# A change to a kernel

A Trainium2 kernel in Tile. Each change is traced through the code before it is run; then its result is given, and at the end why.

## The inputs

From the reference program:

~~~python
D_MODEL = 1024
BATCH = 1
SEQ = 256
DEPTH = 2
CHUNK = 64
Q_BLOCK = 128
NORM_EPS = 1e-6
RWKV_HEADS = 8
RWKV_HEAD_DIM = 64
RWKV_WIDTH = RWKV_HEADS * RWKV_HEAD_DIM
DECAY_LORA = 64
ICLR_LORA = 64
GATE_LORA = 128
DECAY_SCALE = math.exp(-0.5)
LNX_EPS = 64e-5
MLA_HEADS = 8
Q_LORA = 384
KV_LORA = 256
QK_NOPE = 64
QK_ROPE = 32
V_HEAD = 64
ROPE_THETA = 10000.0
D_FF = 2816
N_EXPERTS = 8
TOP_K = 2
D_FF_EXPERT = 3584
N_DENSE = (DEPTH + 1) // 2
N_MOE = DEPTH // 2
SHIFT_SIZES = (RWKV_WIDTH, RWKV_WIDTH, RWKV_WIDTH, DECAY_LORA, ICLR_LORA, GATE_LORA)
REST_SIZES = (Q_LORA, KV_LORA, QK_ROPE, D_MODEL, D_MODEL)
SHIFT_WIDTH = sum(SHIFT_SIZES)
IN_WIDTH = SHIFT_WIDTH + sum(REST_SIZES)
HEAD_DIM = 64
A_HEADS = 8
IDX_HEADS = 4
IDX_DIM = 64
TOPK_MAX = 256
B_HEADS = 4
B_VDIM = 2 * HEAD_DIM
D_A = A_HEADS * HEAD_DIM
D_B = B_HEADS * B_VDIM
FFN_HIDDEN = -(-8 * D_MODEL // (3 * 256)) * 256
EPS = 1e-6
DENSE_Q_BLOCK = 128
SPARSE_Q_BLOCK = 32
POS_OFFSET_MAX = 4096
def setup_inputs(seed=0):
    out = dict(first_inputs(seed))
    for name, value in second_inputs(seed + 1).items():
        if name != "x":
            out[name + "_2"] = value
    return out
def setup_inputs(seed=0):
    import zlib
    import numpy as np
    out = dict(_drawn_inputs(seed))
    spreads = {}
    factors = {'a0': 3.275,
     'k_k': 4.222,
     'lnx_g': 3.534,
     'lnx_b': 4.752,
     'q_norm': 7.506,
     'kv_norm': 3.501,
     'router_b': 3.096,
     'a_q_norm_2': 8.0,
     'a_k_norm_2': 8.0,
     'idx_k_norm_2': 3.684,
     'b_q_norm_2': 4.416,
     'b_k_norm_2': 4.991,
     'b_subln_2': 3.488}
    for name, (base, spread) in spreads.items():
        noise = np.random.default_rng([zlib.crc32(name.encode()), seed]).standard_normal(out[name].shape)
        drawn = base * np.exp(spread * noise) if base else spread * noise
        out[name] = __import__('jax').numpy.asarray(drawn.astype(out[name].dtype))
    for name, factor in factors.items():
        out[name] = (out[name] * factor).astype(out[name].dtype)
    return out
~~~

## The kernel

This version passes the check below. Parts that the changes do not touch are left out, as marked.

~~~python
import math
from collections import namedtuple
from contextlib import ExitStack, contextmanager
from functools import partial
import numpy as np
import concourse.bass as bass
import concourse.tile as tile
from concourse import mybir
from concourse._compat import with_exitstack
F32 = mybir.dt.float32
F32R = mybir.dt.float32r
BF16 = mybir.dt.bfloat16
I32 = mybir.dt.int32
AF = mybir.ActivationFunctionType
OP = mybir.AluOpType
AX = mybir.AxisListType
PSUM = bass.MemoryType.PSUM
D = 1024
T = 256
DECAY_SCALE = math.exp(-0.5)
LNX_EPS = 64e-5
BANKS = {"mix1": (2, 3, 3), "moe": (2, 4, 2)}
# ... lines 23 to 28 stand in the diff
_COLS = []
def _col_layout():
    off, n = {}, 0
    for l in range(2):
        for name, k in (("tshift_mu", 14), ("w0", 4), ("a0", 4), ("k_k", 4), ("k_a", 4), ("r_k", 4),
                        ("lnx_g", 4), ("lnx_b", 4), ("norm_mix", 8), ("norm_ffn", 8), ("q_norm", 3),
# ... lines 35 to 44 left out
class Prog:
    def __init__(self, tc, I, out, ctx, dbg=None):
        self.tc, self.nc, self.I, self.out, self.ctx = tc, tc.nc, I, out, ctx
        self.dbg = dbg or (lambda *a: None)
        p = lambda name, bufs, **k: ctx.enter_context(tc.tile_pool(name=name, bufs=bufs, **k))
        self.cp = p("const", 1)
        self.sm = p("small", 4)
        self.dram = p("dram", 2, space=bass.MemoryType.DRAM)
        self.gatep = p("gate", 2)
        self.ada_pools = ctx.enter_context(ExitStack())
        self.awp = self.ada_pools.enter_context(tc.tile_pool(name="awp", bufs=3))
        self.accp = self.ada_pools.enter_context(tc.tile_pool(name="acc", bufs=1))
# ... lines 57 to 59 left out
        self.queue = [(p, l, j) for l in range(2) for j in range(2) for p in ("norm", "gate")]
        self.done, self.upto, self.running = set(), None, None
# ... lines 62 to 65 left out
    def phase(self, **bufs):
        old = dict(self.pools)
        with ExitStack() as ctx:
            for tag, n in bufs.items():
                self.pools[tag] = ctx.enter_context(self.tc.tile_pool(name=tag, bufs=n))
            yield
        self.pools = old
    @contextmanager
    def weights(self, unit, raw, hi, lo):
        with ExitStack() as ctx:
            self.unit = unit
            self.ring = [ctx.enter_context(self.tc.tile_pool(name=n, bufs=b))
                         for n, b in (("wraw", raw), ("whi", hi), ("wlo", lo))]
            yield
    @contextmanager
    def banks(self, a=3, b=3, c=2):
        with ExitStack() as ctx:
            self.pa, self.pb, self.pc = [ctx.enter_context(self.tc.tile_pool(name=n, bufs=k, space=PSUM))
                                         for n, k in (("pa", a), ("pb", b), ("pc", c))]
            yield
    def tl(self, tag, shape, name, dt=F32):
        return self.pools[tag].tile(shape, dt, name=name, tag=tag)
    def ps(self, pool=None):
        return (pool or self.pb).tile([128, 512], F32, name="psx", tag="ps")
    def fill(self):
        if self.running is None:
            if not self.queue or self.upto is None or self.upto in self.done:
                return
            self.running = self.queue.pop(0)
            self.steps = self.modulate(*self.running)
        if next(self.steps, True):
            self.done.add(self.running)
            self.running = None
    def need(self, key):
        if not self.done and self.running is None:
            self.queue = self.queue[self.queue.index(key):]
        upto, self.upto = self.upto, key
        while key not in self.done:
            self.fill()
        self.upto = upto
    def consts(self):
        nc, cp, I = self.nc, self.cp, self.I
        self.cols = self.const("cols", nc.scalar)
        self.x = cp.tile([128, 2, D], F32, name="x")
        self.silu_c = cp.tile([128, 8], F32, name="silu_c")
        nc.scalar.activation(self.silu_c, self.col("c"), AF.Silu)
        self.ident = self.const("k_ident", nc.scalar)
# ... lines 113 to 123 left out
        self.cos = self.rows = None
# ... lines 125 to 129 left out
    def masks(self):
        nc, cp, const = self.nc, self.cp, self.const
        self.identb = cp.tile([128, 128], BF16, name="identb")
        nc.vector.tensor_copy(self.identb, self.ident)
# ... lines 134 to 138 left out
        self.id64 = const("k_id64")
        self.sel_id = self.id64[:, None, :].to_broadcast([128, 8, 64])
# ... lines 141 to 147 left out
    def ropes(self):
        nc, cp, I = self.nc, self.cp, self.I
        if self.cos is not None:
            return
        with self.phase(e1=4):
            self.angles()
    def angles(self):
        nc, cp, I = self.nc, self.cp, self.I
        freq = self.sm.tile([128, 48], F32, name="freq", bufs=1)
# ... lines 157 to 159 left out
        pi = self.sm.tile([128, 2, 2], I32, name="pi", bufs=1)
        for i, name in enumerate(("positions", "positions_2")):
            nc.scalar.dma_start(pi[:, i], I[name].rearrange("(t p) -> p t", p=128))
        pf = self.sm.tile([128, 2, 2], F32, name="pf", bufs=1)
# ... lines 164 to 169 left out
        big = 12582912.0
        nc.vector.tensor_scalar(n, ang, 1.0 / (2 * math.pi), big, op0=OP.mult, op1=OP.add)
        nc.vector.tensor_scalar(n, n, big, None, op0=OP.subtract)
# ... lines 173 to 184 left out
    def wload(self, w, k0, nk, c0, n):
        nc = self.nc
        raw, hi, lo = [p.tile([128, self.unit], dt, name="w", tag="w")[:, :nk * n]
                       for p, dt in zip(self.ring, (F32, F32R, F32R))]
        r = lambda t: t.rearrange("p (k n) -> p k n", k=nk)
        nc.sync.dma_start(r(raw), w[k0 * 128:(k0 + nk) * 128, c0:c0 + n].rearrange("(k p) n -> p k n", p=128))
        with ExitStack() as after:
            if self.behind:
                after.enter_context(self.tc.issue_after(self.behind.pop()))
            nc.scalar.activation(hi, raw, AF.Copy)
            nc.vector.tensor_sub(lo, raw, hi.bitcast(F32))
        self.due += self.rate
        while self.due >= 1:
            self.due -= 1
            self.fill()
        return r(hi), r(lo)
    def three(self, o, a, b, first, last, **k):
        mm = self.nc.tensor.matmul
        mm(o, a[0], b[0], start=first, stop=False, **k)
        mm(o, a[0], b[1], start=False, stop=False, **k)
        mm(o, a[1], b[0], start=False, stop=last, **k)
    def product(self, o, a, b, first, last):
        if len(a) == 2:
            return self.three(o, a, b, first, last)
        self.nc.tensor.matmul(o, a[0], b[0], start=first, stop=False)
        self.nc.tensor.matmul(o, a[0], b[1], start=False, stop=last)
    def gemm_m(self, *a, **k):
        for _ in self.gemm_steps(*a, **k):
            pass
    def gemm_steps(self, x, w, kt, c0, n, evac, join=1):
        xh, xl = x
        ps = [self.ps(self.pa) for t in range(2)]
        step = min(kt, self.unit // n)
        loads = [(k0, min(step, kt - k0)) for k0 in range(0, kt, step)]
        for g in [loads[i:i + 1] for i in range(len(loads) - join)] + [loads[-join:]]:
            ws = [self.wload(w, k0, nk, c0, n) for k0, nk in g]
            for t in range(2):
                ts = slice(t * 128, t * 128 + 128)
                for (k0, nk), (wh, wl) in zip(g, ws):
                    for k in range(nk):
                        kk = k0 + k
                        h, l = xh[kk // 4][:, kk % 4, ts], xl[kk // 4][:, kk % 4, ts]
                        o = ps[t][:, :n]
                        self.three(o, (h, l), (wh[:, k], wl[:, k]), kk == 0, kk == kt - 1)
# ... lines 229 to 231 left out
    def gemm_s(self, x, w, c0, evac, pool=None):
        nc = self.nc
        xh, xl = x
        ps = self.ps(pool or self.pa)
        step = self.unit // 256
        for k0 in range(0, 8, step):
            wh, wl = self.wload(w, k0, step, c0, 256)
            for c in range(2):
                o = ps[:, c * T:c * T + T]
                cs = slice(c * 128, c * 128 + 128)
                for k in range(step):
                    kk = k0 + k
                    h, l = xh[kk // 4][:, kk % 4], xl[kk // 4][:, kk % 4]
                    self.three(o, (wh[:, k, cs], wl[:, k, cs]), (h, l), kk == 0 and c == 0, kk == 7,
# ... lines 246 to 251 left out
    def split(self, hi, lo, src, scale=1.0):
        nc = self.nc
        nc.scalar.activation(hi, src, AF.Copy, scale=scale)
        if scale == 1.0:
            nc.vector.tensor_sub(lo, src, hi.bitcast(F32))
        else:
            nc.vector.scalar_tensor_tensor(lo, src, scale, hi.bitcast(F32), op0=OP.mult, op1=OP.subtract)
    def split_T(self, x, t, src, nk, k0=0, scale=1.0):
        nc = self.nc
        ts = slice(t * 128, t * 128 + 128)
        for h in range(0, nk, 4):
            m = min(4, nk - h)
            ps = self.ps()
            for k in range(m):
                nc.tensor.transpose(ps[:, k * 128:k * 128 + 128], src[:, (h + k) * 128:(h + k) * 128 + 128], self.ident)
            i = (k0 + h) // 4
            self.split(x[0][i][:, :m, ts], x[1][i][:, :m, ts],
                       ps[:, :m * 128].rearrange("p (k n) -> p k n", k=m), scale)
    def modulate(self, part, l, j):
        nc, I = self.nc, self.I
        w = I["ada_w"][l * 2 + j].rearrange("(k p) n -> p k n", p=128)
        if part == "norm":
            m = self.sm.tile([128, 24], F32, name="adac", bufs=2)
        else:
            gate = self.gatep.tile([128, D], F32, name="gate")
        both, late = "aw" in self.pools, None
        for c0 in (0, D, 512, D + 512) if part == "norm" else (2 * D, 2 * D + 512):
            a = self.pools.get("ac", self.accp).tile([128, 512], F32, name="acc")
            pr = self.ps(self.pc) if both else None
            if part == "gate" and c0 == 2 * D:
                nc.sync.dma_start(gate, I["ada_b"][l * 2 + j:l * 2 + j + 1, 2 * D:].to_broadcast([128, D]))
            nk = 2 if both else 1
            for k0 in range(0, 8, nk):
                rv = self.pools.get("aw", self.awp).tile([128, nk, 512], F32, name="aw")
                nc.sync.dma_start(rv, w[:, k0:k0 + nk, c0:c0 + 512])
# ... lines 287 to 294 left out
                if k0 == 2 and late:
                    late()
                    late = None
                if k0 in (0, 2, 4) if both else k0 in (1, 3, 5):
                    yield
            def close(c0=c0, a=a, pr=None):
                ps = self.ps(self.pa)
                if part == "norm":
                    sl = slice(c0 // 128, c0 // 128 + 4)
                    for k in range(4):
                        ks = slice(k * 128, k * 128 + 128)
# ... lines 306 to 308 left out
                    nc.vector.tensor_tensor(m[:, sl], ps[:, :4], self.col("ada_b", l, j)[:, sl], op=OP.add)
                    if c0 >= D:
                        gs = slice(sl.start - 8, sl.stop - 8)
                        norm = self.col("norm_ffn" if j else "norm_mix", l)
                        nc.vector.scalar_tensor_tensor(m[:, 16:][:, gs], m[:, sl], 1.0, norm[:, gs], op0=OP.add, op1=OP.mult)
                else:
                    hs = slice(c0 - 2 * D, c0 - 2 * D + 512)
                    nc.tensor.matmul(ps, self.ones, a, start=True, stop=True)
                    nc.vector.tensor_tensor(gate[:, hs], gate[:, hs], ps, op=OP.add)
            if both:
                ar = self.tl("ar", [1, 512], "arow")
                nc.scalar.activation(ar, pr[:1], AF.Copy)
                late = partial(close, pr=ar)
            else:
                close()
            if c0 not in (D + 512, 2 * D + 512):
                yield
        if late:
            late()
# ... lines 328 to 347 left out
    def square(self, t, n):
        j = self.sm.tile([128, 512], BF16, name="junk", bufs=1)
        ns = slice(n * 512, n * 512 + 512)
# ... lines 351 to 372 left out
    def row(self, w):
        g = self.gatep.tile([128, D], F32, name="gate")
# ... lines 375 to 377 left out
        ps = self.ps(pool)
# ... lines 379 to 382 left out
    def normed_T(self, r, h, t, pool=None):
        nc = self.nc
        x = self.x[:, t, h * 512:h * 512 + 512]
        xs = self.tl("j2", [128, 512], "xs")
# ... lines 387 to 429 left out
    def tanh_gate(self, w, c0, h, tag="tg", steps=False):
# ... lines 431 to 438 left out
    def gated(self, m, g, x, w, mx=None):
        nc = self.nc
        for n in range(2):
            ns = slice(n * 512, n * 512 + 512)
# ... lines 443 to 461 left out
    def ahead(self, g):
        x = self.pair(8, "hn", "h")
        def half(t, n):
            ns, ts = slice(n * 512, n * 512 + 512), slice(t * 128, t * 128 + 128)
            xs = self.tl("xs", [128, 512], "xg")
# ... lines 467 to 479 left out
    def mix1(self, l):
        I = self.I
        w_in = I["w_in"][l]
        with self.weights(1024, 3, 2, 2):
# ... lines 484 to 486 left out
            with self.phase(h=4, o=2, rp=7, t2=2, tg=2):
# ... lines 488 to 493 left out
                with self.phase(co=1, rk=1, el=3, e1=10, s4=2, zb=3, s2=2, m4=4, m3=4, m2=4, mk=1, m1=3):
                    o = self.pair(4, "o", "o")
                    first, rest = self.rwkv(l, w_in, h)
# ... lines 497 to 537 left out
    def rwkv(self, l, w_in, h):
        nc, I = self.nc, self.I
# ... lines 540 to 574 left out
        for c in range(4):
            cs = slice(c * 128, c * 128 + 128)
# ... lines 577 to 620 left out
    def rwkv_rest(self, l, w_in, h, AR, KB, KB2, k, wc, wag, gup):
# ... lines 622 to 624 left out
        for x, c0 in ((r, 0), (v, 1024)):
# ... lines 626 to 628 left out
        for c in range(4):
            cs = slice(c * 128, c * 128 + 128)
            nc.gpsimd.tensor_tensor(k[:, c], k[:, c], r[:, c], op=OP.mult)
            nc.gpsimd.tensor_tensor(AR[c][:, :, 1], AR[c][:, :, 1], v64(r[:, c]), op=OP.mult)
        for c in range(0, 4, 2):
            pq = self.ps(self.pc)
            for i in range(2):
                cs = slice((c + i) * 128, (c + i) * 128 + 128)
# ... lines 637 to 639 left out
    def rwkv_chain(self, l, TT, AR, KB, KB2, kr, v, gt, wc):
# ... lines 641 to 649 left out
        def gram(ch):
            G = self.tl("c4", [128, 8, 128], "gm")
            for e in range(2):
                p0 = 64 * e
                pg = self.ps(self.pc)
# ... lines 655 to 661 left out
        def values(ch):
            pt = self.ps(self.pc)
# ... lines 664 to 671 left out
        for ch in range(4):
# ... lines 673 to 681 left out
            Z = self.tl("c2", [128, 8, 64], "z")
# ... lines 683 to 687 left out
            if ch < 3:
# ... lines 689 to 694 left out
                for e in range(2):
                    es = slice(64 * e, 64 * e + 64)
# ... lines 697 to 731 left out
    def carried(self, KB2, wc, ch):
# ... lines 733 to 737 left out
        pt = self.ps(self.pc)
# ... lines 739 to 743 left out
    def group_norm(self, l, t, ys, bv, gt, y):
# ... lines 745 to 756 left out
        pt = self.ps(self.pc)
# ... lines 758 to 767 left out
    def solve(self, AR, KB):
# ... lines 769 to 771 left out
        NT = self.tl("s4", [128, 2, 8, 64], "nt")
# ... lines 773 to 807 left out
        halves = (slice(0, 64), slice(64, 128))
        Z = [self.tl("zb", [128, 8, 128], "zb") for i in range(3)]
# ... lines 810 to 819 left out
        def rest(beside):
# ... lines 821 to 831 left out
            H = []
            for i in range(2):
                inverse(Dm[:, i], i, nx[0])
                blocks(Z[2], Dm[:, i])
                p1, p2 = times(Z[i], Dm[:, i]), times(Z[2], NT[:, i])
# ... lines 837 to 841 left out
            for step in range(2):
                for i in range(2):
                    p3 = times(Z[i], H[i])
# ... lines 845 to 855 left out
    def softmax_pv(self, t, score, scale, v, vw, mask, out):
# ... lines 857 to 863 left out
        for j in range(8 // g):
# ... lines 865 to 870 left out
            sl = slice(hs[0], hs[-1] + 1, 2)
# ... lines 872 to 876 left out
            P = self.tl("m2", [128, 512], "P")
# ... lines 878 to 880 left out
            pt = self.ps()
            for i in range(4):
                nc.tensor.transpose(pt[:, i * 128:i * 128 + 128], P[:, i * 128:i * 128 + 128], self.ident)
            PT = self.tl("m2", [128, 512], "PT")
# ... lines 885 to 905 left out
        nc, I = self.nc, self.I
# ... lines 907 to 934 left out
        for c0 in range(0, 768, 256):
# ... lines 936 to 1000 left out
    def ffn(self, h, w1, c1, w3, c3, w2, evac, r=None):
        nc = self.nc
        rows = lambda a: a.rearrange("p (c s) -> p c s", c=2)
        rb = None if r is None else r[:, None, :].to_broadcast([128, 2, T])
        a = self.pair(22, "a", "a4")
        for f in range(11):
            sl = [None]
# ... lines 1008 to 1024 left out
            self.gemm_s(h, w3, c3 + f * 256, ev3)
        for n in range(2):
            self.gemm_m(a, w2, 22, n * 512, 512, lambda t, ps: evac(t, n, ps), join=JF if n else 1)
    def ffn1(self):
        I = self.I
        def evac(*a):
            self.need(("gate", 0, 1))
            self.add_gated(self.gates[0, 1])(*a)
        with self.weights(1024, 4, 4, 4):
# ... lines 1034 to 1036 left out
            with self.phase(h=4, a4=12, f2=6, mu=2):
                h = self.norm_pair(*self.ada[0, 1])
                self.ffn(h, I["ffn_w1"][0], 0, I["ffn_w3"][0], 0, I["ffn_w2"][0], evac)
    def block2(self):
        I = self.I
        if self.rows is None:
# ... lines 1043 to 1046 left out
        with self.weights(1024, 4, 4, 4), self.phase(h=4, tab=2, tn=6):
# ... lines 1048 to 1056 left out
    def open_rows(self):
        self.row_pools = self.ctx.enter_context(ExitStack())
        self.rows = self.row_pools.enter_context(self.tc.tile_pool(name="rows", bufs=2, side="right"))
    def gains(self):
        nc, I = self.nc, self.I
        self.gf, self.gg = [self.rows.tile([128, D], F32, name="gain", tag="row") for i in range(2)]
        for g, w in ((self.gf, I["norm_final"]), (self.gg, I["attn_norm_2"][0])):
            nc.scalar.dma_start(g, w[None].to_broadcast([128, D]))
        nc.gpsimd.tensor_tensor(self.gg, self.gg, self.gf, op=OP.mult)
    def enter(self):
        nc = self.nc
        r = self.sm.tile([128, 4], F32, name="rstd", bufs=2)
        s1 = self.sm.tile([128, 2], F32, name="ss1", bufs=1)
        with self.phase(xs=4):
# ... lines 1071 to 1082 left out
            nc.vector.tensor_scalar(r[:, :2], s1, 1.0 / D, 1e-6, op0=OP.mult, op1=OP.add)
            nc.vector.tensor_tensor(r[:, 2:], self.ss[:, 0], self.ss[:, 1], op=OP.add)
            nc.vector.tensor_scalar(r[:, 2:], r[:, 2:], 1.0 / D, None, op0=OP.mult)
# ... lines 1086 to 1090 left out
    def ffn2(self, l, h, r, norm):
        I, nc = self.I, self.nc
        with self.phase(a4=12, f2=6, rr=1, xs=3):
            rr = self.tl("rr", [128, T], "rr")
            ps = self.ps()
            for t in range(2):
                d = self.tl("xs", [128, 128], "rd")
                nc.vector.tensor_scalar(d, self.ident, r[:, t:t + 1], None, op0=OP.mult)
                nc.tensor.matmul(ps[:, t * 128:t * 128 + 128], self.ones, d, start=True, stop=True)
            nc.scalar.copy(rr, ps[:, :T])
            x = half = None
            if norm is not None:
                x, half = self.ahead(self.row(norm))
# ... lines 1104 to 1106 left out
        nc, I = self.nc, self.I
# ... lines 1108 to 1151 left out
    def heads_T(self, dst, src, t):
        ps = self.ps()
        for c in range(4):
            self.nc.tensor.transpose(ps[:, c * 128:c * 128 + 128], src[:, c * 128:c * 128 + 128], self.ident)
        self.copy2(dst[:, :, t * 128:t * 128 + 128], ps.rearrange("p (c n) -> p c n", c=4))
    def mix2(self, l, h, r, tab, norm):
        nc, I = self.nc, self.I
        w = I["w_in_2"][l]
        with self.phase(qk=6, y4=4, m2=6, n2=11, n1=7, sb=2, tg=4, gb=2, mg=2, mu=2, xs=2):
            bias = self.index(l, w, h, r, tab)
            def qk(c0, name, rq=None):
# ... lines 1163 to 1174 left out
                self.gemm_m(h, w, 8, c0, 512, evac)
                return dst
            def vals(c0):
                v = self.tl("qk", [128, 2, 512], "v2")
                self.gemm_m(h, w, 8, c0, 512, lambda t, ps: self.copy2(v[:, t], ps, r[:, t:t + 1]))
                return v
            def gates(n0):
                g = []
                for n in range(n0, n0 + 2):
# ... lines 1184 to 1192 left out
                    g.append(tg)
                return g
            ra, rb = [self.sm.tile([128, 2, 8], F32, name="rq", bufs=2) for i in range(2)]
# ... lines 1196 to 1199 left out
            m = [self.tl("mg", [128, D], "mg") for t in range(2)]
# ... lines 1201 to 1204 left out
            x, half = self.ahead(self.row(norm))
            self.merged(mx, I["w_out_2"][l], self.add_plain(half))
            return x, self.x_rstd(True)
    def index(self, l, w, h, r, tab):
# ... lines 1209 to 1213 left out
        for t in range(2):
# ... lines 1215 to 1222 left out
            for c in range(2):
                nc.tensor.transpose(ps[:, c * 128:c * 128 + 128], q[:, c * 2:c * 2 + 2].rearrange("p h c -> p (h c)"),
                                    self.ident)
            nc.tensor.transpose(ps[:, 256:384], k.rearrange("p h c -> p (h c)"), self.ident)
            ts = slice(t * 128, t * 128 + 128)
# ... lines 1228 to 1230 left out
        for t in range(2):
            ts = slice(t * 128, t * 128 + 128)
            nk = (t + 1) * 128
            iw = self.sm.tile([128, 4], F32, name="iw", bufs=2)
            nc.vector.tensor_scalar(iw, ix[t][:, 320:324], 0.5 * 0.125, None, op0=OP.mult)
            sc = self.tl("n1", [128, T], "sc")
            first = True
            for e in range(2):
                ps = self.ps()
                es = slice(64 * e, 64 * e + 64)
                for c in range(2):
                    nc.tensor.matmul(ps[:, c * T:c * T + nk], qT[es, c, ts], kT[es, :nk], start=True, stop=True)
                for c in range(2):
                    r = self.tl("n1", [128, T], "rl")
                    nc.scalar.activation(r[:, :nk], ps[:, c * T:c * T + nk], AF.Relu)
                    wh = iw[:, 2 * c + e:2 * c + e + 1]
                    if first:
                        nc.vector.tensor_scalar(sc[:, :nk], r[:, :nk], wh, None, op0=OP.mult)
                    else:
                        nc.vector.scalar_tensor_tensor(sc[:, :nk], r[:, :nk], wh, sc[:, :nk], op0=OP.mult, op1=OP.add)
                    first = False
# ... lines 1252 to 1259 left out
            bias.append(b)
        return bias
    def sparse(self, q, rq, k, v, bias):
        nc = self.nc
        y = self.pair(4, "ya", "y4")
        for t in range(2):
            ts = slice(t * 128, t * 128 + 128)
            def score(ps, h, nk):
                es = slice(64 * (h % 2), 64 * (h % 2) + 64)
                nc.tensor.matmul(ps, q[es, h // 2, ts], k[es, h // 2, :nk], start=True, stop=False)
# ... lines 1270 to 1280 left out
    def diff(self, l, q, rq, k, v):
        nc, I = self.nc, self.I
# ... lines 1283 to 1288 left out
        lm = self.sm.tile([128, 4], F32, name="lm", bufs=2)
# ... lines 1290 to 1297 left out
        for t in range(2):
            ts = slice(t * 128, t * 128 + 128)
            def score(ps, h, nk):
                es = slice(64 * (h % 2), 64 * (h % 2) + 64)
                nc.tensor.matmul(ps, q[es, h // 2, ts], k[es, h // 2, :nk], start=True, stop=False)
# ... lines 1303 to 1320 left out
            self.softmax_pv(t, score, rq[:, t], lambda kt, h: v[:, kt, (h // 2) * 128:(h // 2) * 128 + 128], 128, mask, out)
        return y
    def moe(self):
        nc, tc, I = self.nc, self.tc, self.I
        self.need(("norm", 1, 1))
        self.need(("gate", 1, 1))
# ... lines 1327 to 1333 stand in the diff
                t = self.tl("kc", list(a.shape), n)
                nc.scalar.dma_start(t, a)
                setattr(self, n, t)
            self.sums = self.od.tile([128, 2, 128], BF16, name="sums")
            nc.gpsimd.tensor_copy(self.sums[:, 0], self.before)
            nc.gpsimd.memset(self.sums[:, 1], 1.0)
# ... lines 1340 to 1346 stand in the diff
            of = lambda e: [w[bass.ds(e, 1)].rearrange("o k n -> (o k) n") for w in ws]
# ... lines 1348 to 1356 stand in the diff
    def more(self, h, gate, n, job, j):
        with self.tc.If(n > j, preferred_fallthrough_block=False):
            self.stream(h, [job(j)], gate)
            if j < 2:
                self.more(h, gate, n, job, j + 1)
    def order(self, comb, pos, count):
        nc = self.nc
        tile = lambda shape, name, dt=F32: self.od.tile(shape, dt, name=name)
        v, hot, m, tie = tile([128, 5, 8], "ov"), tile([128, 10, 8], "hot"), tile([128, 8, 8], "om"), tile([128, 8, 8], "ot")
        key, rank, cap, over, cum = [v[:, i] for i in range(5)]
# ... lines 1367 to 1369 left out
        kf, ke = key[:, None, :].to_broadcast(wide), key[:, :, None].to_broadcast(wide)
        nc.vector.tensor_tensor(tie, kf, ke, op=OP.is_equal)
        nc.vector.tensor_tensor(tie, tie, self.tri8, op=OP.mult)
        nc.vector.tensor_tensor(m, kf, ke, op=OP.is_lt)
        nc.vector.tensor_tensor(m, m, tie, op=OP.add)
        nc.vector.tensor_reduce(rank, m, axis=AX.X, op=OP.add)
# ... lines 1376 to 1381 stand in the diff
        for j in range(3):
            nc.vector.scalar_tensor_tensor(hot[:, 7 + j], cum, float(j + 1), over, op0=OP.is_equal, op1=OP.mult)
        p, q, r = tile([128, 10, 2, 8], "pickp"), tile([128, 2, 10, 2], "pick"), tile([128, 10, 8], "picke")
        rest = tile([128, 2, 8], "prest")
        nc.vector.tensor_tensor(rest, pos, cap[:, None, :].to_broadcast([128, 2, 8]), op=OP.subtract)
        for i, js, src in ((0, slice(0, 7), pos), (0, slice(7, 10), rest), (1, slice(0, 10), comb)):
            n = js.stop - js.start
# ... lines 1389 to 1400 stand in the diff
        nc.scalar.dma_start(rw, I["router_w"][0].rearrange("(k p) e -> p k e", p=128))
        rb = cp.tile([128, 8], F32, name="rb")
        nc.scalar.dma_start(rb, I["router_b"][0:1].to_broadcast([128, 8]))
        logits = cp.tile([128, 2, 8], F32, name="logits")
        pl = self.ps(self.pc)
        fs = []
        def use(t, k0, f):
# ... lines 1408 to 1410 left out
            fs.append((t, k0, f))
        def keep(t, k0, f):
            ps = self.ps()
            for k in range(4):
                nc.tensor.transpose(ps[:, k * 128:k * 128 + 128], f[:, k], self.ident)
            ks = slice(k0 * 128, k0 * 128 + 512)
            self.split(h[t][0][:, ks], h[t][1][:, ks], ps)
        with self.phase(j2=8):
# ... lines 1419 to 1425 left out
    def route(self, logits):
        nc, od = self.nc, self.od
        tile = lambda shape, name: od.tile(shape, F32, name=name)
        comb, pos, count = tile([128, 2, 8], "comb"), tile([128, 2, 8], "pos"), tile([128, 8], "count")
        sel = od.tile([128, 2, 8], BF16, name="sel")
# ... lines 1431 to 1440 left out
        ps = self.ps()
        before, ones = self.sums[:, 0], self.sums[:, 1]
# ... lines 1443 to 1447 left out
        nc.vector.tensor_scalar(pos, sel, -4096.0, 4096.0, op0=OP.mult, op1=OP.add)
        nc.vector.tensor_tensor(pos, ps[:, :16].rearrange("p (t e) -> p t e", t=2), pos, op=OP.add)
# ... lines 1450 to 1455 left out
        nc.vector.tensor_reduce(v[:, :2], q[:, :, :2].rearrange("p t i e -> p i t e"), axis=AX.X, op=OP.add)
        nc.vector.tensor_tensor(v[:, 2], v[:, 1], v[:, 0], op=OP.subtract)
        nc.scalar.activation(v[:, 2], v[:, 2], AF.Exp)
        nc.vector.tensor_scalar(v[:, 3], v[:, 2], 1.0, None, op0=OP.add)
        nc.vector.reciprocal(v[:, 0], v[:, 3])
        nc.vector.tensor_tensor(v[:, 1], v[:, 2], v[:, 0], op=OP.mult)
        nc.vector.tensor_tensor(s, s, v[:, :2, :, None].to_broadcast([128, 2, 2, 8]), op=OP.mult)
        nc.vector.tensor_tensor(comb, s[:, 0], s[:, 1], op=OP.add)
        return comb, pos, count
    def onehot(self, pos, small):
        P = []
        for t in range(2):
            p = self.tl("oh", [128, 128], "oneh", F32R)
            i = self.iota[:, None, :64].to_broadcast([128, 2, 64]) if small else self.iota
            o = p.rearrange("p (h n) -> p h n", h=2) if small else p
            self.nc.vector.tensor_scalar(o, i, pos[:, t:t + 1], None, op0=OP.is_equal)
            P.append(p)
        return P
    def gather(self, h, pos, comb, small=False):
        nc = self.nc
        P = self.onehot(pos, small)
        x = [self.tl("xe", [128, 8, 128], "xe", F32R) for i in range(1 if small else 2)]
        n = 64 if small else 128
        for i in range(2):
            for k4 in range(0, 8, 512 // n):
                ks = range(k4, k4 + 512 // n)
                ps = self.ps().rearrange("p (k n) -> p k n", n=n)
                for k in ks:
                    for t in range(2):
                        nc.tensor.matmul(ps[:, k - k4], h[t][i][:, k * 128:k * 128 + 128], P[t][:, :n], start=t == 0,
                                         stop=t == 1)
                self.copy2(x[0][:, :, i * 64:i * 64 + 64] if small else x[i][:, k4:k4 + 4], ps)
        ps = self.ps(self.pc)
        for t in range(2):
            nc.tensor.matmul(ps[:, 256:257], P[t].bitcast(F32), comb[:, t:t + 1], start=t == 0, stop=t == 1)
        cs = self.sm.tile([128, 1], F32, name="cs")
        nc.vector.tensor_copy(cs, ps[:, 256:257])
        ps = self.ps(self.pc)
        PT = [self.tl("oh", [128, 128], "pt", F32R) for t in range(2)]
        for t in range(2):
# ... lines 1496 to 1562 stand in the diff
            for g in range(2 * len(a)):
                k0 = c0 // 128 + g * 2
                wh, wl = self.wload(jobs[j].w2, k0, 2, 0, D)
                for i, ns in halves:
                    for k in range(2):
# ... lines 1568 to 1605 stand in the diff
    cols = np.zeros((128, NCOLS), f)
    for key, (n, k) in COLS.items():
        if key == "c":
            v = a["c"][0]
        elif key[0] == "ada_b":
            v = a["ada_b"][key[1], key[2], :2 * D]
# ... lines 1612 to 1614 left out
    o = {"cols": cols, "x": a["x"][0], "positions": a["positions"][0], "positions_2": a["positions_2"][0],
         "ada_w": a["ada_w"].reshape(4, D, 3 * D), "ada_b": a["ada_b"].reshape(4, 3 * D)}
# ... lines 1617 to 1650 left out
def kernel(**inputs):
# ... lines 1652 to 1655 left out
    arrays, I = {}, {}
# ... lines 1657 to 1659 left out
        I[name] = nc.dram_tensor(f"in_{name}_dram", a.shape, mybir.dt.from_np(a.dtype), kind="ExternalInput").ap()
    out = nc.dram_tensor("out_0_dram", (T, D), F32, kind="ExternalOutput").ap()
# ... lines 1662 to 1664 left out
    return r.results[0]["out_0_dram"].reshape(1, T, D)
~~~

## The check

Each version is built for the chip and then run in the instruction-level simulator with its race detector on. The run must end, and the outputs must be finite and agree with the reference within bounds. A version can fail by a data race, a semaphore race, a deadlock, NaN or inf, wrong values, a read of memory that it has not written, or a refusal by the build. The simulator fills memory that was never written with NaN and refuses most reads of bytes that still belong to an earlier tile. Tile gives a tile its slot at its first write; tiles of one tag take their slots in the order in which the code first writes them, while other ready work may be reordered; a deadlock over slots is found when the kernel is built.

## Change 1, to the kernel above

~~~diff
--- before.py
+++ after.py
@@ -23,6 +23,7 @@
 NEG = -float(2 ** 100)
 JM, JF = 2, 2
 RATES = 0.4, 0.65, 0.8
+BESIDE = ((1,), (0, 3), (), (0, 3), (), (0, 3), ())
 Job = namedtuple("Job", "pos comb w1 w3 w2 small")
 MARK = -3.0e38
 FILL = -1.0e30
@@ -1327,7 +1328,7 @@
         self.ada_pools.close()
         self.open_rows()
         g, s = self.ada[1, 1]
-        with self.weights(2048, 6, 4, 3), self.phase(t4=4, kc=3), tc.tile_pool(name="od", bufs=1) as self.od:
+        with self.weights(2048, 5, 4, 3), self.phase(t4=4, kc=3), tc.tile_pool(name="od", bufs=1) as self.od:
             h = [[self.tl("t4", [128, D], "ht", F32R) for i in range(2)] for t in range(2)]
             for i, n in enumerate(("iota", "before", "tri8")):
                 a = I["k_" + n]
@@ -1340,7 +1341,7 @@
             self.experts(h, self.gates[1, 1], *self.route_h(g, s, h))
     def experts(self, h, gate, comb, pos, count):
         nc, tc, I = self.nc, self.tc, self.I
-        with self.phase(xe=4, eu=2, ea=6, ey=4, oh=8):
+        with self.phase(xe=6, eu=2, ea=6, ey=4, oh=10):
             ws = [I[k][0] for k in ("moe_w1", "moe_w3", "moe_w2")]
             first = self.gather(h, pos[:, :, 0], comb[:, :, 0])
             pick = self.order(comb, pos, count)
@@ -1348,9 +1349,11 @@
             es = [nc.sync.value_load(pick["num"][0:1, j:j + 1], min_val=1, max_val=7) for j in range(7)]
             job = lambda j, e, small=False: Job(pick["pos"][:, j], pick["comb"][:, j], *of(e), small)
             jobs = [Job(pos[:, :, 0], comb[:, :, 0], *(w[0] for w in ws), False)]
-            jobs += [job(j, es[j], j < 3) for j in (0, 3, 1, 4, 2, 5, 6)]
+            jobs += [job(j, es[j], j < 3) for j in (0, 3, 1, 4, 2, 5)]
+            full = [self.gather(h, pick["pos"][:, 6], pick["comb"][:, 6]),
+                    self.gather(h, pick["next"], pick["comb"][:, 6], True)]
+            self.stream(h, jobs, gate, (full, *of(es[6])), BESIDE, first)
             self.gains()
-            self.stream(h, jobs, gate, first)
             n = nc.values_load(pick["num"][0:1, 10:11], min_val=0, max_val=3)
             self.more(h, gate, n, lambda j: job(7 + j, nc.sync.value_load(pick["num"][0:1, 7 + j:8 + j], min_val=0,
                                                                           max_val=7)), 0)
@@ -1376,6 +1379,7 @@
         nc.vector.tensor_tensor(hot[:, :7], rank[:, None, :].to_broadcast([128, 7, 8]),
                                 self.iota[:, :7, None].to_broadcast([128, 7, 8]), op=OP.is_equal)
         nc.vector.tensor_scalar(cap, rank, 2.5, 64.0, op0=OP.is_gt, op1=OP.mult)
+        nc.vector.scalar_tensor_tensor(cap, hot[:, 6], 64.0, cap, op0=OP.mult, op1=OP.add)
         nc.vector.tensor_scalar(cap, cap, 64.0, None, op0=OP.add)
         nc.vector.tensor_tensor(over, count, cap, op=OP.is_gt)
         nc.vector.tensor_tensor_scan(cum, self.ones[:, :8], over, 0.0, OP.mult, OP.add)
@@ -1389,12 +1393,14 @@
             nc.vector.tensor_tensor(p[:, js], src[:, None].to_broadcast([128, n, 2, 8]),
                                     hot[:, js, None, :].to_broadcast([128, n, 2, 8]), op=OP.mult)
             nc.vector.tensor_reduce(q[:, i, js], p[:, js], axis=AX.X, op=OP.add)
+        after = tile([128, 2], "after")
+        nc.vector.tensor_scalar(after, q[:, 0, 6], -128.0, None, op0=OP.add)
         e, num = tile([128, 11], "ef"), tile([128, 11], "num", I32)
         nc.vector.tensor_tensor(r, hot, self.iota[:, None, :8].to_broadcast([128, 10, 8]), op=OP.mult)
         nc.vector.tensor_reduce(e[:, :10], r, axis=AX.X, op=OP.add)
         nc.vector.tensor_copy(e[:, 10:], cum[:, 7:])
         nc.vector.tensor_copy(num, e)
-        return {"num": num, "pos": q[:, 0], "comb": q[:, 1]}
+        return {"num": num, "pos": q[:, 0], "comb": q[:, 1], "next": after}
     def route_h(self, g, s, h):
         nc, I, cp = self.nc, self.I, self.od
         rw = cp.tile([128, 8, 8], F32, name="rw")
@@ -1496,67 +1502,77 @@
             nc.tensor.transpose(ps[:, t * 128:t * 128 + 128], P[t].bitcast(F32), self.ident)
             nc.scalar.activation(PT[t], ps[:, t * 128:t * 128 + 128], AF.Copy)
         return x, PT, cs
-    def hidden(self, x, w1, w3, c0, n, small=False):
-        nc = self.nc
-        cuts = [slice(i, i + 512) for i in range(0, n, 512)]
+    def hidden(self, xs, w1, w3, c0, n):
+        nc = self.nc
+        cuts = [(x, slice(i, i + 512)) for x in xs for i in range(0, n, 512)]
         pg = []
         for w in (w1, w3):
             pg.append([self.ps() for c in cuts])
             step = 2048 // n
             for k0 in range(0, 8, step):
                 wh, wl = self.wload(w, k0, step, c0, n)
-                for sl, ps in zip(cuts, pg[-1]):
+                for (x, sl), ps in zip(cuts, pg[-1]):
                     for k in range(step):
                         kk = k0 + k
-                        self.product(ps, x(kk), (wh[:, k, sl], wl[:, k, sl]), kk == 0, kk == 7)
-        if small:
-            return self.hidden_T(pg)
-        us = []
-        for p1, p3 in zip(*pg):
-            u = self.tl("eu", [128, 512], "eu")
-            nc.scalar.activation(u, p1, AF.Silu)
-            nc.vector.tensor_tensor(u, u, p3, op=OP.mult)
-            us.append(u)
+                        self.product(ps, [p[:, kk] for p in x], (wh[:, k, sl], wl[:, k, sl]), kk == 0, kk == 7)
+        made = [(self.hidden_T if len(x) == 1 else self.hidden_P)(p1, p3) for (x, sl), p1, p3 in zip(cuts, *pg)]
+        return lambda: [m() for m in made]
+    def hidden_P(self, p1, p3):
+        nc = self.nc
+        u = self.tl("eu", [128, 512], "eu")
+        nc.scalar.activation(u, p1, AF.Silu)
+        nc.vector.tensor_tensor(u, u, p3, op=OP.mult)
         def transposed():
-            out = []
-            for u in us:
-                ps = self.ps(self.pc)
+            ps = self.ps(self.pc)
+            for k in range(4):
+                nc.tensor.transpose(ps[:, k * 128:k * 128 + 128], u[:, k * 128:k * 128 + 128], self.ident)
+            a = [self.tl("ea", [128, 4, 128], "ea", F32R) for i in range(2)]
+            self.split(a[0], a[1], ps.rearrange("p (k n) -> p k n", k=4))
+            return a
+        return transposed
+    def hidden_T(self, p1, p3):
+        nc = self.nc
+        us = [self.tl("ea", [128, 512], "eh") for i in range(2)]
+        for u, p in zip(us, (p1, p3)):
+            nc.scalar.copy(u, p)
+        def transposed():
+            ps = self.ps(self.pc).rearrange("p (i k n) -> p i k n", i=2, k=4)
+            for i in range(2):
                 for k in range(4):
-                    nc.tensor.transpose(ps[:, k * 128:k * 128 + 128], u[:, k * 128:k * 128 + 128], self.ident)
-                a = [self.tl("ea", [128, 4, 128], "ea", F32R) for i in range(2)]
-                self.split(a[0], a[1], ps.rearrange("p (k n) -> p k n", k=4))
-                out.append(a)
-            return out
+                    nc.tensor.matmul(ps[:, i, k], us[i][:, k * 128:k * 128 + 128], self.id64, start=True, stop=True)
+            v = self.tl("eu", [128, 4, 64], "ev")
+            nc.scalar.activation(v, ps[:, 0], AF.Silu)
+            nc.vector.tensor_tensor(v, v, ps[:, 1], op=OP.mult)
+            a = self.tl("ea", [128, 4, 128], "ea", F32R)
+            self.split(a[:, :, :64], a[:, :, 64:], v)
+            return [a]
         return transposed
-    def hidden_T(self, pg):
-        nc = self.nc
-        us = []
-        for ps in zip(*pg):
-            us.append([self.tl("ea", [128, 512], "eh") for p in ps])
-            for u, p in zip(us[-1], ps):
-                nc.scalar.copy(u, p)
-        def transposed():
-            out = []
-            for u in us:
-                ps = self.ps(self.pc).rearrange("p (i k n) -> p i k n", i=2, k=4)
-                for i in range(2):
-                    for k in range(4):
-                        nc.tensor.matmul(ps[:, i, k], u[i][:, k * 128:k * 128 + 128], self.id64, start=True, stop=True)
-                v = self.tl("eu", [128, 4, 64], "ev")
-                nc.scalar.activation(v, ps[:, 0], AF.Silu)
-                nc.vector.tensor_tensor(v, v, ps[:, 1], op=OP.mult)
-                a = self.tl("ea", [128, 4, 128], "ea", F32R)
-                self.split(a[:, :, :64], a[:, :, 64:], v)
-                out.append([a])
-            return out
-        return transposed
-    def stream(self, h, jobs, gate, got=None):
+    def stream(self, h, jobs, gate, big=None, beside=(), got=None):
         nc = self.nc
         fetch = lambda j: self.gather(h, j.pos, j.comb, j.small)
         got = {0: got or fetch(jobs[0])}
-        y, parts, end = {}, {}, len(jobs) - 1
+        y, late, done, end = {}, None, 0, len(jobs) - 1
+        if big:
+            acc = [self.rows.tile([128, D], F32, name="acc", tag="row") for t in range(2)]
         groups = [(i * 1024, min(1024, 3584 - i * 1024)) for i in range(4)]
         halves = [(i, slice(i * 512, i * 512 + 512)) for i in range(2)]
+        def weighted(outs, cs):
+            parts = []
+            for (i, ns), o in zip(halves, outs):
+                p = [self.tl("ey", [128, 512], "ey", F32R) for _ in range(2)]
+                u = self.tl("eu", [128, 512], "yu")
+                nc.vector.scalar_tensor_tensor(u, o, cs, gate[:, ns], op0=OP.mult, op1=OP.mult)
+                self.split(p[0], p[1], u)
+                parts.append(p)
+            return parts
+        def scatter(back, parts):
+            for (i, ns), p in zip(halves, parts):
+                for t in range(2):
+                    ps = self.ps(self.pc)
+                    nc.tensor.matmul(ps, back[t], p[0], start=True, stop=False)
+                    nc.tensor.matmul(ps, back[t], p[1], start=False, stop=True)
+                    o = self.x[:, t, ns]
+                    nc.vector.tensor_tensor(o, o, ps, op=OP.add)
         def second(j, c0, a):
             if c0 == 0:
                 y[j] = [self.ps(self.pa) for i in range(2)]
@@ -1568,38 +1584,40 @@
                         x = [p[:, g % 2 * 2 + k] for p in a[g // 2]]
                         self.product(y[j][i], x, (wh[:, k, ns], wl[:, k, ns]), k0 + k == 0, k0 + k == 27)
             if k0 == 26:
-                parts[j] = []
+                y[j] = weighted(y[j], got[j][2])
+        def second_big(c0, a):
+            w = [self.wload(big[3], c0 // 128 + g * 2, 2, 0, D) for g in range(2)]
+            for t in range(2):
                 for i, ns in halves:
-                    p = [self.tl("ey", [128, 512], "ey", F32R) for _ in range(2)]
-                    u = self.tl("eu", [128, 512], "yu")
-                    nc.vector.scalar_tensor_tensor(u, y[j][i], got[j][2], gate[:, ns], op0=OP.mult, op1=OP.mult)
-                    self.split(p[0], p[1], u)
-                    parts[j].append(p)
-                del y[j]
-        def scatter(j):
-            for i, ns in halves:
-                p = parts[j][i]
-                for t in range(2):
                     ps = self.ps(self.pc)
-                    nc.tensor.matmul(ps, got[j][1][t], p[0], start=True, stop=False)
-                    nc.tensor.matmul(ps, got[j][1][t], p[1], start=False, stop=True)
-                    o = self.x[:, t, ns]
-                    nc.vector.tensor_tensor(o, o, ps, op=OP.add)
-            del got[j], parts[j]
-        rows = lambda x: lambda k: [p[:, k] for p in x]
-        late = None
+                    for k in range(4):
+                        wh, wl = w[k // 2]
+                        self.product(ps, [p[:, k] for p in a[t]], (wh[:, k % 2, ns], wl[:, k % 2, ns]), k == 0, k == 3)
+                    o = acc[t][:, ns]
+                    if c0:
+                        nc.vector.tensor_tensor(o, o, ps, op=OP.add)
+                    else:
+                        nc.vector.tensor_copy(o, ps)
+            if c0 == 3072:
+                for o, (x, back, cs) in zip(acc, big[0]):
+                    scatter(back, weighted([o[:, ns] for i, ns in halves], cs))
         for j, job in enumerate(jobs):
             for g, (c0, n) in enumerate(groups):
-                made = self.hidden(rows(got[j][0]), job.w1, job.w3, c0, n, job.small)
+                made = self.hidden([got[j][0]], job.w1, job.w3, c0, n)
                 if late:
                     late()
                 if g == 1 and j:
-                    scatter(j - 1)
+                    scatter(got.pop(j - 1)[1], y.pop(j - 1))
                 late = partial(second, j, c0, made())
+                if big and g in beside[j]:
+                    made = self.hidden([b[0] for b in big[0]], big[1], big[2], done * 512, 512)
+                    late()
+                    late = partial(second_big, done * 512, made())
+                    done += 1
                 if g == 2 and j < end:
                     got[j + 1] = fetch(jobs[j + 1])
         late()
-        scatter(end)
+        scatter(got[end][1], y[end])
 def host(inputs):
     a = {k: np.asarray(v) for k, v in inputs.items()}
     f = np.float32
~~~

### Trace

1. The diff in order.
- `BESIDE`: seven tuples of group numbers.
- `moe`: the `wraw` ring goes from 6 to 5 slots of 2048 floats.
- `experts` pools: `xe` 4 to 6 and `oh` 8 to 10; `eu=2`, `ea=6`, `ey=4` stay.
- `experts` body: job 6 leaves the list; `full` gathers a 128-row and a 64-row part of expert `es[6]`; `stream` takes `big`; `gains` moves after `stream`.
- `order`: `cap` gains 64 for rank 6; a new tile `after` is returned as `"next"`.
- `hidden`: takes a list of inputs; split into `hidden_P` and `hidden_T` per cut.
- `stream`: `acc` in the `row` tag, `weighted`, `scatter`, `second_big`; `second_big` uses `pc` banks, `acc`, `eu`, `ey` and `self.x`.

2. `BESIDE`. Jobs are 0 full, 1 small (`es[0]`), 2 full, 3 small, 4 full, 5 small, 6 full. Entries give 1+2+0+2+0+2+0 = 7 big steps, and 7 * 512 = 3584. `done` is 0 in job 0, 1 and 2 in job 1, 3 and 4 in job 3, 5 and 6 in job 5. The last big step has `done * 512` = 3072 and is made at job 5, g 3. The count is right.

3. Space. `wraw` loses 8 KiB per partition, `xe` gains 2 * 4 KiB, `oh` gains 2 * 512 B, `after` is 8 B before padding: growth near 1 KiB. The total cannot be formed from the printed lines.

4. `order`. `cap` for rank 6 becomes 64 + 64 + 64 = 192, ranks 3 to 5 have 128, ranks 0 to 2 have 64. `full` covers positions 0 to 127 and, through `after` = pos - 128, 64 more. `hot[:, 6]` is written by the `is_equal` line just before. `q[:, 0, 6]` is reduced in the loop before `after` is written. `rest` uses the new `cap`, so the remainder starts at 192. Consistent.

5. `xe`, `oh`, `cs`. Big holds 2+1 `xe`, a full job 2, a prefetched small one 1: 6. `oh`: big `PT` 4, current job 2, prefetch 2 one-hots and 2 `PT`: 10. `cs` in `sm` has 4 buffers: 2 big, 1 current, 1 next. All fit exactly.

6. `acc` and `gain`. Both use tag `row` with 2 slots. `acc` is first written by `tensor_copy(o, ps)` at c0 = 0, and added to later. `gains` now comes after `stream`, so its DMA waits for the last reads of `acc`. Closed by that move.

7. Banks of `hidden`. `moe` has pa 2, pb 4, pc 2. A full group has 2 cuts for w1 and 2 for w3: 4 pb tiles. The big step has two inputs with one cut each: also 4. Step is 2048 // 512 = 4, two loads per weight. Both fit.

8. `ea` slots. Job 0 g 1: `second(0, 1024)` still holds 4, the big `hidden_T` writes 2 `eh`: 6. Then `late()` frees 4, and `made()` writes 2 + 1. Job 1 g 1: the big step's 3 are live when the small hidden writes 4 `eh`: 7 over 6. Is that a deadlock? The fourth `eh` waits for `second_big`'s matmuls; those need weight tiles and `pc`, and write no `ea` at c0 = 512. The next `pc` and `ea` writes of `made()` come later. Other ready work may pass the blocked copy, so the slot comes free. It closes.

9. `ey` over the last big step. Job 5 g 3 runs `made = self.hidden(...)` for big, then `late()`, which is `second(5, 3072, a)`. There `len(a)` is 1, so g is 0 and 1 and `k0` reaches 24 + 2 = 26; `y[5] = weighted(...)` writes 2 halves * 2 = 4 `ey` tiles. All 4 slots are taken. They are last read by `scatter(got.pop(j - 1)[1], y.pop(j - 1))` at j = 6, g = 1.
`late` is now `second_big(3072)`. At job 6 g 0, `late()` runs it, with `if c0 == 3072:` true, and `scatter(back, weighted(...))` for the first big part wants 4 more `ey`. That is before job 6 g 1.

10. Can reordering get past this? The slots come free when job 5's scatter matmuls have read `p[0]` and `p[1]`. Each of those writes a tile of `self.ps(self.pc)`, tag `ps`, pool `pc`. In the code's order the big scatter's `pc` tiles stand earlier: 2 halves * 2 t = 4 for the first part. Tiles of one tag get first writes in code order, so job 5's scatter tiles cannot be written before the big ones. The first big tile's matmul reads the big `p[0]`, an `ey` tile that waits for job 5's release. Big `ey` waits for job 5's scatter, that waits for big `pc`, that waits for big `ey`. A cycle, independent of the schedule.

11. `eu` at the same place. Job 6 g 0 is full, n = 1024: two `hidden_P` calls write 2 `eu` tiles, filling `eu=2`. Their readers are the transposes of `made()`, called after `late()`, and they write `pc` tiles. Inside `late()`, `weighted` wants an `eu` for `yu`. It waits for those transposes, whose `pc` tiles stand behind the big scatter's, which need the `ey` split from `yu`. A second cycle of the same kind. In the version before, `late()` at this place only made the parts and did no scatter, so no `pc` tile stood between `yu` and the transposes.

12. Do earlier groups meet it sooner? For c0 below 3072 `second_big` uses only `pc` and `acc`. At job 1 g 3 and job 3 g 3, `second(j, 3072)` writes `yu` with one big `u` live: 2 slots, enough. Its `ey` wants 4, the earlier job's being scattered at that job's g 1. No earlier cycle.

13. Remaining places. `a[t]` in `second_big` matches `big[0]` by index: t = 0 has two tiles, t = 1 one. `product` takes both lengths. The scatter adds into `self.x` are on one engine, with dependencies tracked. No data error shows.

14. Weighing: steps 10 and 11 give slot cycles at job 6 g 0, certain from the order of first writes and found while the kernel is built. The 1 KiB of growth is an unformed total and much less likely to matter. The forecast is a deadlock over slots.

Verdict before the run: it deadlocks (chance of passing: 4 in 100).

### Result

The version deadlocked.

~~~text
DeadlockException: Deadlock detected!
Tile gate_21537 (needed by I-21538, InstDMACopy from kernel.py::376) is waiting for a slot of tag 'gate' (without tag= or offset=, a tile's tag is its name) of pool 'gate' (bufs=2); all of that tag's slots are held by gate_21257, gate_6395.
Tile gain_16420 (needed by I-16422, InstDMACopy from kernel.py::1065) is waiting for a slot of tag 'row' of pool 'rows' (bufs=2); all of that tag's slots are held by acc_8805, acc_8806.
Tile yu_15620 (needed by I-15621, InstTensorScalarPtr from kernel.py::1564) is waiting for a slot of tag 'eu' of pool 'eu' (bufs=2); all of that tag's slots are held by eu_15552, eu_15555.
Tile w_15904 (needed by I-15907, InstTensorTensor from kernel.py::196) is waiting for a slot of tag 'w' (without tag= or offset=, a tile's tag is its name) of pool 'wlo' (bufs=3); all of that tag's slots are held by w_15850, w_15868, w_15886.
Tile w_15957 (needed by I-15960, InstActivation from kernel.py::195) is waiting for a slot of tag 'w' (without tag= or offset=, a tile's tag is its name) of pool 'whi' (bufs=4); all of that tag's slots are held by w_15849, w_15867, w_15885, w_15903.
Tile w_16030 (needed by I-16033, InstDMACopy from kernel.py::191) is waiting for a slot of tag 'w' (without tag= or offset=, a tile's tag is its name) of pool 'wraw' (bufs=5); all of that tag's slots are held by w_15902, w_15956, w_15974, w_15992, w_16010.
If the tiles on a line above must be live at the same time, raise bufs= for their tag or give some of them another tag.
  line 1680, in kernel: with _tile.TileContext(nc) as tc:
~~~

## Trying a fix

Step 11 found this: `yu_15620` waits in `eu` (2 slots) for `eu_15552` and `eu_15555`, the two job 6 group 0 tiles. Step 10's `ey` cycle stands behind it. The big part's `weighted` and `scatter` must follow `scatter(got[end][1], y[end])`, where both tags are drained.

~~~diff
--- before.py
+++ after.py
@@ -1599,7 +1599,4 @@
                     else:
                         nc.vector.tensor_copy(o, ps)
-            if c0 == 3072:
-                for o, (x, back, cs) in zip(acc, big[0]):
-                    scatter(back, weighted([o[:, ns] for i, ns in halves], cs))
         for j, job in enumerate(jobs):
             for g, (c0, n) in enumerate(groups):
@@ -1619,4 +1616,7 @@
         late()
         scatter(got[end][1], y[end])
+        if big:
+            for o, (x, back, cs) in zip(acc, big[0]):
+                scatter(back, weighted([o[:, ns] for i, ns in halves], cs))
 def host(inputs):
     a = {k: np.asarray(v) for k, v in inputs.items()}
~~~

At the end every `eu` has been transposed and each `scatter` frees its 4 `ey` before the next `weighted`. At job 6 group 0, `second_big` then writes only `pc` and `acc`. The big `oh`, `cs` and `acc` tiles live longer, but no gather follows inside `stream`, and `gains` comes after it. Only the order of additions into `self.x` changes. What remains is the unformed space total or a fault in values that the deadlock hid. Chance of passing: 85 in 100.

The patched version passed the check.

The run confirms that, with the two lines moved, the version builds and its values agree with the reference; the patched version was not run on a chip. The repair gives up the overlap of the big part's `scatter` with job 6, and keeps `acc` live longer. One correction to the forecast: at job 6 group 0 `second_big` writes not "only `pc` and `acc`" but also `w` tiles, through `self.wload`. The try's "must follow" is also stricter than the fault asks: by the code, the two lines could stand in job 6 group 1 after the call of `made()`, since job 5's scatter and that group's transposes are written by then. That place was not run.

## Why change 1 failed

The deciding rule is the stated one that tiles of one tag are first written in code order. Work placed in `late()` therefore puts its `pc` tiles ahead of those of `made()` in the same group, and of job 5's scatter in the next. The `pc` link is read from the code, since the message lists no `psx`.

On a chip. The build stops while the instructions are being ordered, so no program exists and nothing reaches a chip.

The trace in hindsight. Step 11 decided it, and step 10 describes the second cycle, over `ey`. The message does not show that one, because `p[0]` is first written after `yu`; the patch takes away both at once, so no run tested step 10 alone. Step 8's closing, that a seventh `ea` tile is only a delay, is borne out: the patched version keeps that place and passes. Step 12 says that `second_big` below 3072 "uses only `pc` and `acc`", which leaves out the `w` tiles of `self.wload`; its finding of no earlier cycle stands, since the patched version keeps those groups and passes. Step 3 left the space total open, and the passing build settles that the pools fit.

To carry over. When work that writes tiles of a tag is placed ahead of other writers of that tag, check whether it waits, before its own write, for a slot of another tag that only those later writers free. Count the slots at the last trip of the side job as well as the first.
